# A change to a kernel

A Trainium2 kernel in Tile for eight cores. Each change is traced through the code before it is run; then its result is given, and at the end why.

## The reference

~~~python
import math
import jax, jax.numpy as jnp
from jax import lax
import numpy as np
D_MODEL = 2048
BATCH = 1
SEQ = 512
DEPTH = 1
CHUNK = 64
LEFT_CHUNKS = 8
BAND = LEFT_CHUNKS + 1
N_HEADS = 16
HEAD_DIM = 64
ATTN_WIDTH = N_HEADS * HEAD_DIM
MAX_REL = 128
POOL_WINDOWS = (2, 4, 8, 16)
N_POOL_GROUPS = len(POOL_WINDOWS)
POOL_WIDTH = D_MODEL // 2
POOL_GROUP = POOL_WIDTH // N_POOL_GROUPS
IN_WIDTH = 3 * ATTN_WIDTH + POOL_WIDTH + 2 * D_MODEL
D_FF = ((8 * D_MODEL + 3 * 256 - 1) // (3 * 256)) * 256
EPS = 1e-6
NEG_INF = -1e30
kernel_name = "hybrid_chunk_attn_pool_gated_block"
def rms_norm(x, g):
    xf = x.astype(jnp.float32)
    y = xf * lax.rsqrt(jnp.mean(xf * xf, axis=-1, keepdims=True) + EPS)
    return (y * g.astype(jnp.float32)).astype(x.dtype)
def chunked_rel_attention(q, k, v, rel_bias):
    B, S, _ = q.shape
    nc = S // CHUNK
    qc = q.reshape(B, nc, CHUNK, N_HEADS, HEAD_DIM)
    pad = ((0, 0), (LEFT_CHUNKS * CHUNK, 0), (0, 0))
    kp = jnp.pad(k, pad).reshape(B, nc + LEFT_CHUNKS, CHUNK, N_HEADS, HEAD_DIM)
    vp = jnp.pad(v, pad).reshape(B, nc + LEFT_CHUNKS, CHUNK, N_HEADS, HEAD_DIM)
    band_idx = jnp.arange(nc)[:, None] + jnp.arange(BAND)[None, :]
    kb = kp[:, band_idx].reshape(B, nc, BAND * CHUNK, N_HEADS, HEAD_DIM)
    vb = vp[:, band_idx].reshape(B, nc, BAND * CHUNK, N_HEADS, HEAD_DIM)
    scale = 1.0 / math.sqrt(HEAD_DIM)
    s = jnp.einsum('bnihd,bnjhd->bhnij', qc, kb).astype(jnp.float32) * scale
    i = jnp.arange(CHUNK)
    j = jnp.arange(BAND * CHUNK)
    dist = LEFT_CHUNKS * CHUNK + i[:, None] - j[None, :]
    rel_idx = jnp.clip(dist, -MAX_REL, MAX_REL) + MAX_REL
    bias = rel_bias.astype(jnp.float32)[:, rel_idx]
    key_pos = (jnp.arange(nc)[:, None] - LEFT_CHUNKS) * CHUNK + j[None, :]
    valid = key_pos >= 0
    s = s + bias[None, :, None]
    s = jnp.where(valid[None, None, :, None, :], s, NEG_INF)
    p = jax.nn.softmax(s, axis=-1).astype(v.dtype)
    o = jnp.einsum('bhnij,bnjhd->bnihd', p, vb)
    return o.reshape(B, S, ATTN_WIDTH)
def multiscale_pool(u, pool_w, pool_scale):
    B, S, _ = u.shape
    uf = u.astype(jnp.float32)
    cs = jnp.concatenate([jnp.zeros((B, 1, POOL_WIDTH), jnp.float32),
                          jnp.cumsum(uf, axis=1)], axis=1)
    t = jnp.arange(S)
    outs = []
    for g, w in enumerate(POOL_WINDOWS):
        sl = slice(g * POOL_GROUP, (g + 1) * POOL_GROUP)
        lo = jnp.maximum(t + 1 - w, 0)
        cnt = (t + 1 - lo).astype(jnp.float32)[None, :, None]
        mean = (cs[:, 1:, sl] - cs[:, lo, sl]) / cnt
        outs.append(mean - uf[..., sl])
    d = jnp.stack(outs, axis=2).astype(u.dtype)
    y = jnp.einsum('bsgc,gce->bsge', d, pool_w).reshape(B, S, POOL_WIDTH)
    return y * pool_scale
def swiglu(h, w_gate_up, w_down):
    gu = h @ w_gate_up
    gate, up = gu[..., :D_FF], gu[..., D_FF:]
    return (jax.nn.silu(gate) * up) @ w_down
def setup_float32(seed: int = 0) -> dict:
    key = jax.random.key(0)
    ks = jax.random.split(key, 16)
    f32 = jnp.float32
    def nrm(k, shape, fan_in):
        return jax.random.normal(k, shape, f32) * (fan_in ** -0.5)
    def gain(k, shape):
        return 1.0 + 0.02 * jax.random.normal(k, shape, f32)
    return {
        "x": jax.random.normal(ks[0], (BATCH, SEQ, D_MODEL), f32),
        "norm_mix": gain(ks[1], (DEPTH, D_MODEL)),
        "w_in": nrm(ks[2], (DEPTH, D_MODEL, IN_WIDTH), D_MODEL),
        "rel_bias": 0.1 * jax.random.normal(ks[3], (DEPTH, N_HEADS, 2 * MAX_REL + 1), f32),
        "pool_w": nrm(ks[4], (DEPTH, N_POOL_GROUPS, POOL_GROUP, POOL_GROUP), POOL_GROUP),
        "pool_scale": gain(ks[5], (DEPTH, POOL_WIDTH)),
        "w_branch_a": nrm(ks[6], (DEPTH, ATTN_WIDTH, D_MODEL), ATTN_WIDTH),
        "w_branch_b": nrm(ks[7], (DEPTH, POOL_WIDTH, D_MODEL), POOL_WIDTH),
        "w_out": nrm(ks[8], (DEPTH, D_MODEL, D_MODEL), D_MODEL),
        "norm_ffn": gain(ks[9], (DEPTH, D_MODEL)),
        "w_gate_up": nrm(ks[10], (DEPTH, D_MODEL, 2 * D_FF), D_MODEL),
        "w_down": nrm(ks[11], (DEPTH, D_FF, D_MODEL), D_FF),
        "norm_final": gain(ks[12], (D_MODEL,)),
    }
def reference_float32(x, norm_mix, w_in, rel_bias, pool_w, pool_scale, w_branch_a, w_branch_b,
              w_out, norm_ffn, w_gate_up, w_down, norm_final):
    a0 = 3 * ATTN_WIDTH
    a1 = a0 + POOL_WIDTH
    a2 = a1 + D_MODEL
    for l in range(DEPTH):
        h = rms_norm(x, norm_mix[l])
        z = h @ w_in[l]
        q = z[..., :ATTN_WIDTH]
        k = z[..., ATTN_WIDTH:2 * ATTN_WIDTH]
        v = z[..., 2 * ATTN_WIDTH:a0]
        u = z[..., a0:a1]
        gate_a = jax.nn.sigmoid(z[..., a1:a2])
        gate_b = jax.nn.sigmoid(z[..., a2:])
        y_a = chunked_rel_attention(q, k, v, rel_bias[l])
        y_b = multiscale_pool(u, pool_w[l], pool_scale[l])
        merged = gate_a * (y_a @ w_branch_a[l]) + gate_b * (y_b @ w_branch_b[l])
        x = x + merged @ w_out[l]
        x = x + swiglu(rms_norm(x, norm_ffn[l]), w_gate_up[l], w_down[l])
    return rms_norm(x, norm_final)
_drawn_inputs = setup_float32
def setup_float32(seed=0):
    import zlib
    import numpy as np
    out = dict(_drawn_inputs(seed))
    spreads = {}
    factors = {'norm_mix': 5.199,
     'rel_bias': 8.0,
     'pool_scale': 5.705,
     'norm_ffn': 14.193,
     'norm_final': 8.448}
    for name, (base, spread) in spreads.items():
        noise = np.random.default_rng([zlib.crc32(name.encode()), seed]).standard_normal(out[name].shape)
        drawn = base * np.exp(spread * noise) if base else spread * noise
        out[name] = __import__('jax').numpy.asarray(drawn.astype(out[name].dtype))
    for name, factor in factors.items():
        out[name] = (out[name] * factor).astype(out[name].dtype)
    return out
def setup_inputs():
    return {k: jnp.asarray(v).astype(jnp.bfloat16) for k, v in setup_float32(0).items()}
def reference(**inputs):
    out = reference_float32(**{k: v.astype(jnp.float32) for k, v in inputs.items()})
    return jax.tree.map(lambda v: v.astype(jnp.bfloat16), out)
~~~

## The kernel

This version passes the check below. Parts that the changes do not touch are left out, as marked.

~~~python
import math
from contextlib import ExitStack
import ml_dtypes
import numpy as np
import concourse.bass as bass
import concourse.tile as tile
from concourse import mybir
BF = mybir.dt.bfloat16
F32 = mybir.dt.float32
I32 = mybir.dt.int32
ACT = mybir.ActivationFunctionType
ALU = mybir.AluOpType
AX = mybir.AxisListType
ALL = ("core_a", "core_b", "hbm")
GROUPS = [list(range(8))]
D = 2048
S = 512
FF = 5632
FFC = 704
EPS = 1e-6
def input_shard_spec():
    return {
        "w_branch_a": (None, None, ALL),
        "w_branch_b": (None, None, ALL),
        "w_out": (None, None, ALL),
        "w_down": (None, None, ALL),
    }
# ... lines 28 to 40 left out
def kernel(tc, ins, outs):
# ... lines 42 to 47 left out
    pid = nc.partition_id(engines=[mybir.EngineType.SP])
    es = ExitStack()
    with es:
# ... lines 51 to 53 left out
        sp = es.enter_context(tc.sbuf_pool(name="sp", bufs=2))
        ps = es.enter_context(tc.psum_pool(name="ps", bufs=1))
        def mm_ps(nm="mm"):
            return ps.tile([128, 512], F32, tag="mm", bufs=6, name=nm)
        def tr_ps(nm="tr"):
            return ps.tile([128, 1024], BF, tag="tr", bufs=2, name=nm)
        anti_t = cp.tile([128, 128], BF, name="anti")
        anti = anti_t[:]
        ones_t = cp.tile([128, 2], BF, name="ones")
        ones = ones_t[:, 0:1]
        ident_t = cp.tile([128, 128], BF, name="ident")
# ... lines 65 to 68 left out
        wa = wp.tile([128, 8, 256], BF, name="wa")
        wc = wp.tile([128, 8, 256], BF, name="wc")
        wo = wp.tile([128, 16, 256], BF, name="wo")
        wgu = wp.tile([128, 16, 2 * FFC], BF, name="wgu")
        mall = [rp.tile([128, 8, 520], BF, name=f"mall{h}") for h in range(2)]
        xall = [rp.tile([128, 8, 516], BF, name=f"xall{h}") for h in range(2)]
        yall = xall
        ypay = [rp.tile([128, 512], BF, name=f"ypay{h}") for h in range(2)]
        mpay = [rp.tile([128, 512], BF, name=f"mpay{h}") for h in range(2)]
        xpay = [rp.tile([128, 516], BF, name=f"xpay{h}") for h in range(2)]
        Rb = cp.tile([128, 512], F32, name="Rb")
        R2b = cp.tile([128, 512], F32, name="R2b")
        rcol = cp.tile([128, 4], F32, name="rcol")
        tg = cp.tile([128, 2, 4, 256], BF, name="tg")
        x1 = [cp.tile([128, 2, 256], BF, name=f"x1_{h}") for h in range(2)]
        aT = [cp.tile([128, 6, 256], BF, name=f"aT{h}") for h in range(2)]
        gv = cp.tile([16, 128], BF, name="gv")
        gv2 = cp.tile([10, 128], BF, name="gv2")
        gT = cp.tile([128, 26], F32, name="gT")
        gfin = cp.tile([128, 256], BF, name="gfin")
        gmix, psc, gffn = gT[:, 0:16], gT[:, 16:24], gT[:, 24:26]
        mhalf = cp.tile([128, 2], F32, name="mhalf")
# ... lines 91 to 95 left out
        warm = cp.tile([128, 512], BF, name="warm")
        nc.vector.memset(warm[:], 1.0)
        s1 = es.enter_context(ExitStack())
        s1p = s1.enter_context(tc.sbuf_pool(name="s1p", bufs=1))
        xT = s1p.tile([128, 16, 512], BF, name="xT")
        win = s1p.tile([128, 16, 1024], BF, name="win")
        qk = s1p.tile([128, 2, 512], BF, name="qk")
        vu = s1p.tile([128, 4, 256], BF, name="vu")
        han = s1p.tile([128, 2, 2, 128], BF, name="han")
        band = s1p.tile([128, 3, 128], BF, name="band")
        pwT = s1p.tile([128, 2, 1024], BF, name="pwT")
        xo = cp.tile([128, 2, 512], BF, name="xo")
        rbx = ypay[1][0:2, :]
        rfar = s1p.tile([2, 1], F32, name="rfar")
        sqj = wc[:].rearrange("p k n -> p (k n)")
        xr = [s1p.tile([128, 2048], BF, name=f"xr{t}", tag="xr", bufs=2) for t in range(4)]
        wb = s1p.tile([128, 8, 256], BF, name="wb")
        dp = es.enter_context(tc.tile_pool(name="dp", bufs=1, space=bass.MemoryType.DRAM))
        rbd = dp.tile([2, 512], BF, name="rbd")
        ld = nc.sync.dma_start
        lda = nc.scalar.dma_start
        def wcols(k0, n, ks=slice(0, 16)):
            return w_in[128 * ks.start:128 * ks.stop, bass.ds(pid * n + k0, n)].rearrange("(k p) n -> p k n", p=128)
        def loads_a():
            lda(out=gv[:], in_=ins["norm_mix"][0].rearrange("(k p) -> k p", p=128))
            for c in (0, 1024):
                ld(out=xr[0][:, c:c + 1024], in_=x[0:128, c:c + 1024])
            ld(out=xr[1][:], in_=x[128:256, :])
            ld(out=rbx[:, 0:257], in_=rb[bass.ds(pid * 2, 2), :])
            for k in range(0, 16, 4):
                ld(out=win[:, k:k + 4, 512:768], in_=wcols(4096, 256, slice(k, k + 4)))
            for k in range(0, 16, 8):
                ld(out=win[:, k:k + 8, 768:1024], in_=wcols(6144, 256, slice(k, k + 8)))
        def loads_b():
            nc.vector.tensor_copy(rfar[:], rbx[:, 256:257])
            nc.vector.tensor_scalar(rbx[:, 0:257], rbx[:, 0:257], rfar[:], 8.0, op0=ALU.subtract, op1=ALU.mult)
            nc.vector.memset(rbx[:, 257:512], 0.0)
            ld(out=rbd[:], in_=rbx)
            ld(out=win[:, :, 0:128], in_=wcols(0, 128))
            src = rbd[0:1, 1:129]
            for h in range(2):
                ld(out=han[:, h], in_=bass.AP(tensor=src.tensor, offset=src.offset + 512 * h, ap=[[1, 128], [128, 2], [1, 128]]))
            for k in range(0, 16, 8):
                ld(out=win[:, k:k + 8, 128:256], in_=wcols(1024, 128, slice(k, k + 8)))
            for b in range(2):
                nc.sync.dma_start_transpose(out=xT[:, 8 * b:8 * b + 8, 256:512], in_=x[256:512, 1024 * b:1024 * b + 1024])
            for n, c0 in enumerate((2048, 3072)):
                ld(out=win[:, :, 256 + n * 128:384 + n * 128], in_=wcols(c0, 128))
            ld(out=xr[2][:], in_=x[256:384, :])
            ld(out=xr[3][:], in_=x[384:512, :])
            ld(out=band[:], in_=band_d[bass.ds((pid // 2) * 128, 128), :].rearrange("p (a t) -> p a t", a=3))
            ld(out=wb[:], in_=ins["w_branch_b"][0].rearrange("(k p) n -> p k n", p=128))
            nc.sync.dma_start_transpose(out=pwT[:], in_=ins["pool_w"][0].rearrange("g c e -> (g c) e"))
            nc.sync.dma_start_transpose(out=xo[:], in_=x[:, bass.ds(pid * 256, 256)])
            ld(out=gv2[0:8, :], in_=ins["pool_scale"][0].rearrange("(k p) -> k p", p=128))
            ld(out=gv2[8:10, :], in_=ins["norm_ffn"][0, bass.ds(pid * 256, 256)].rearrange("(k p) -> k p", p=128))
            ld(out=wa[:], in_=ins["w_branch_a"][0].rearrange("(k p) n -> p k n", p=128))
        wguv = ins["w_gate_up"][0]
        def load_gu(pieces):
            for c0, f0, w, k0, k1 in pieces:
                nc.gpsimd.memset(wgu[0:1, k0:k0 + 1, c0:c0 + 1], 0.0)
            for c0, f0, w, k0, k1 in pieces:
                ld(out=wgu[:, k0:k1, c0:c0 + w],
                   in_=wguv[k0 * 128:k1 * 128, bass.ds(pid * FFC + f0, w)].rearrange("(k p) n -> p k n", p=128))
        GA = [(0, 0, 704, k, k + 4) for k in range(0, 16, 4)]
        UP = [(768, FF, 640, k, k + 4) for k in range(0, 16, 4)]
        UL = [(704, FF + 640, 64, 0, 16)]
        mm = nc.tensor.matmul
        def rstd(dst, ss):
            nc.vector.tensor_scalar(dst, ss, 1.0 / D, EPS, op0=ALU.mult, op1=ALU.add)
            nc.gpsimd.tensor_tensor(dst, dst, mhalf[:, 0:dst.shape[-1]], ALU.pow)
        def rows_rep(cols):
            rxs = []
            for c in cols:
                hi = sp.tile([128, 128], BF, name="rxh", bufs=4)
                lo = sp.tile([128, 128], BF, name="rxl", bufs=4)
                nc.vector.tensor_copy(hi[:], c.to_broadcast([128, 128]))
                nc.vector.tensor_tensor(lo[:], c.to_broadcast([128, 128]), hi[:], ALU.subtract)
                rxs.append((hi, lo))
            return rxs
        def rows_bcast(dst, rxs):
            p = mm_ps("rbc")
            for i, (hi, lo) in enumerate(rxs):
                for n, rx in enumerate((hi, lo)):
                    mm(p[:, 128 * i:128 * (i + 1)], lhsT=rx[:], rhs=ident, start=(n == 0), stop=(n == 1))
            nc.vector.tensor_copy(dst, p[:, 0:256])
        def bc3(ap2, n):
            return ap2.unsqueeze(1).to_broadcast([128, n, ap2.shape[-1]])
        def warmup():
            p = mm_ps("warm")
            for _ in range(7):
                mm(p[:], lhsT=warm[:, 0:128], rhs=warm[:], start=True, stop=True)
        def gains(c0, gv):
            n = gv.shape[0]
            p = tr_ps("gtr")
            nc.tensor.transpose(p[:, 0:n], gv[:], ident[0:n, 0:n])
            nc.vector.tensor_copy(gT[:, c0:c0 + n], p[:, 0:n])
        def xpose(t, b):
            p = ps.tile([128, 1024], BF, tag="mm", bufs=6, name="xtr")
            for j in range(8):
                k = 8 * b + j
                nc.tensor.transpose(p[:, 128 * j:128 * (j + 1)], xr[t][:, 128 * k:128 * (k + 1)], ident)
            return p
        def xpose_dve(p, t, b, j):
            k = 8 * b + j
            g = gmix[:, k:k + 4].unsqueeze(2).to_broadcast([128, 4, 128])
            nc.vector.tensor_tensor(xT[:, k:k + 4, 128 * t:128 * (t + 1)],
                                    p[:, 128 * j:128 * j + 512].rearrange("p (k t) -> p k t", k=4), g, ALU.mult)
        def xpose_act(p, t, b):
            for j in range(8):
                k = 8 * b + j
                nc.scalar.activation(xT[:, k, 128 * t:128 * (t + 1)], p[:, 128 * j:128 * j + 128], ACT.Copy,
                                     scale=gmix[:, k:k + 1])
        def xstat(t):
            ss = sp.tile([128, 1], F32, name="ss", bufs=4)
            nc.scalar.activation(sqj, xr[t][:], ACT.Square, accum_out=ss[:])
            return ss
        def xstat_dve(t, i, s2):
            xv = xr[t][:, 1024 * i:1024 * i + 1024]
            nc.vector.scalar_tensor_tensor(aT[i][:, 0:4, :].rearrange("p j t -> p (j t)"), xv, 1.0, xv,
                                           op0=ALU.mult, op1=ALU.mult, accum_out=s2[:, i:i + 1])
            if i == 1:
                nc.vector.tensor_tensor(s2[:, 0:1], s2[:, 0:1], s2[:, 1:2], ALU.add)
        def rcols(t, ss):
            rstd(rcol[:, t:t + 1], ss[:, 0:1])
        def rb_half(hf):
            rows_bcast(Rb[:, 256 * hf:256 * hf + 256], rows_rep([rcol[:, 2 * hf + i:2 * hf + i + 1] for i in range(2)]))
        def proj(p, hf, c0, m, ks=range(16)):
            tk = slice(256 * hf, 256 * hf + 256)
            for k in ks:
                mm(p[:, 256 * m:256 * m + 256], lhsT=win[:, k, c0 + 128 * m:c0 + 128 * m + 128], rhs=xT[:, k, tk],
                   start=(k == 0), stop=(k == 15))
        def qk_evac(p, hf):
            tk = slice(256 * hf, 256 * hf + 256)
            if hf == 1:
                for m in range(2):
                    nc.vector.tensor_tensor(qk[:, m, tk], p[m][:, 0:256], Rb[:, tk], ALU.mult)
                return
            nc.vector.tensor_tensor(qk[:, :, tk], p[:].rearrange("p (m t) -> p m t", m=2), bc3(Rb[:, tk], 2), ALU.mult)
        def vu_mm(t, ks=range(16), p=None):
            p = p or mm_ps("vup")
            for k in ks:
                mm(p[:, 0:256], lhsT=xT[:, k, 128 * t:128 * t + 128], rhs=win[:, k, 256:512], start=(k == 0), stop=(k == 15))
            if ks[-1] == 15:
                nc.scalar.activation(vu[:, t, :], p[:, 0:256], ACT.Copy, scale=rcol[:, t:t + 1])
            return p
        def gate_mm(hf, ab, m, ks=range(16), p=None):
            p = p or mm_ps("gp")
            tk = slice(256 * hf, 256 * hf + 256)
            for k in ks:
                c0 = 512 + 256 * ab + 128 * m
                mm(p[:, 0:256], lhsT=win[:, k, c0:c0 + 128], rhs=xT[:, k, tk], start=(k == 0), stop=(k == 15))
            return p
        def gate_evac(p, hf, ab, m):
            z = sp.tile([128, 256], F32, name="zg0", tag="zf")
            nc.vector.tensor_tensor(z[:], p[:, 0:256], Rb[:, 256 * hf:256 * hf + 256], ALU.mult)
            nc.scalar.activation(tg[:, hf, 2 * ab + m, :], z[:], ACT.Tanh, scale=0.5)
        Ps, PTs = {}, {}
        def scores(t):
            scores_b(t, scores_a(t))
        def scores_a(t):
            P = Ps[t] = s1p.tile([128, 2, 512], BF, name="P", bufs=2)
            nk = 128 * (t + 1)
            sps, sms = [], []
            for h in range(2):
                s = mm_ps("sp")
                sps.append(s)
                hp = slice(64 * h, 64 * h + 64)
                mm(s[:, 0:nk], lhsT=qk[hp, 0, 128 * t:128 * t + 128], rhs=qk[hp, 1, 0:nk], start=True, stop=False)
            for h in range(2):
                s = sps[h]
                if t >= 1:
                    mm(s[:, nk - 256:nk - 128], lhsT=han[:, h, 1, :], rhs=anti, start=False, stop=False)
                mm(s[:, nk - 128:nk], lhsT=han[:, h, 0, :], rhs=anti, start=False, stop=True)
                mx = sp.tile([128, 1], F32, name="mx")
                nc.vector.tensor_reduce(mx[:], s[:, 0:nk], AX.X, ALU.max)
                nb = sp.tile([128, 1], F32, name="nb")
                nc.vector.tensor_scalar(nb[:], mx[:], -0.125, None, op0=ALU.mult)
                sm = sp.tile([128, 1], F32, name="sm", bufs=4)
                nc.scalar.activation(P[:, h, 0:nk], s[:, 0:nk], ACT.Exp, bias=nb[:], scale=0.125, accum_out=sm[:])
                sms.append(sm)
            return sms
        def scores_b(t, sms):
            P = Ps[t]
            nk = 128 * (t + 1)
            for h in range(2):
                rs = sp.tile([128, 1], F32, name="rs")
                nc.vector.reciprocal(rs[:], sms[h][:])
                nc.vector.tensor_scalar(P[:, h, 0:nk], P[:, h, 0:nk], rs[:], None, op0=ALU.mult)
        def ptrans(t):
            P = Ps[t]
            nk = 128 * (t + 1)
            pt = tr_ps("ptr")
            for h in range(2):
                for j in range(t + 1):
                    nc.tensor.transpose(pt[:, 512 * h + 128 * j:512 * h + 128 * j + 128], P[:, h, 128 * j:128 * j + 128], ident)
            PT = PTs[t] = s1p.tile([128, 2, 512], BF, name="PT", bufs=2)
            nc.vector.tensor_copy(PT[:, :, 0:nk], pt[:].rearrange("p (h k) -> p h k", h=2)[:, :, 0:nk])
        def y_ps():
            return mm_ps("yp"), ps.tile([128, 512], F32, tag="tr", bufs=2, name="yq")
        def pv(yp, t):
            PT = PTs[t]
            ya, yb = yp
            c = slice(128 * (t % 2), 128 * (t % 2) + 128)
            cu = slice(256 + c.start, 256 + c.stop)
            mm(ya[:, cu], lhsT=vu[:, t, 128:256], rhs=band[:, 0 if t == 0 else 1, :], start=True, stop=(t == 0))
            if t >= 1:
                mm(ya[:, cu], lhsT=vu[:, t - 1, 128:256], rhs=band[:, 2, :], start=False, stop=True)
            for j in range(t + 1):
                for h, y in enumerate((ya, yb)):
                    mm(y[64 * h:64 * h + 64, c], lhsT=vu[:, j, 64 * h:64 * h + 64],
                       rhs=PT[:, h, 128 * j:128 * j + 128], start=(j == 0), stop=(j == t))
        def y_evac(yp, hf):
            ya, yb = yp
            nc.scalar.activation(ypay[hf][0:64, :], ya[0:64, :], ACT.Copy)
            nc.vector.tensor_copy(ypay[hf][64:128, 0:256], yb[64:128, 0:256])
            nc.scalar.activation(ypay[hf][64:128, 256:512], ya[64:128, 256:512], ACT.Copy)
        def fold_scale(ks):
            for k in ks:
                if k < 5:
                    nc.vector.tensor_scalar(wb[:, k, :], wb[:, k, :], psc[:, k:k + 1], None, op0=ALU.mult)
                else:
                    nc.scalar.activation(wb[:, k, :], wb[:, k, :], ACT.Copy, scale=psc[:, k:k + 1])
        def gain_half(hf, b):
            tk = slice(256 * hf, 256 * hf + 256)
            for k in range(8 * b, 8 * b + 8):
                nc.vector.tensor_scalar(xT[:, k, tk], xT[:, k, tk], gmix[:, k:k + 1], None, op0=ALU.mult)
        def fold_mm(g):
            p = mm_ps("wcp")
            for a in range(2):
                for e in range(2):
                    mm(p[:, 256 * a:256 * a + 256], lhsT=pwT[:, e, 256 * g + 128 * a:256 * g + 128 * a + 128],
                       rhs=wb[:, 2 * g + e, :], start=(e == 0), stop=(e == 1))
            nc.scalar.activation(wc[:, 2 * g:2 * g + 2, :], p[:].rearrange("p (a n) -> p a n", a=2), ACT.Copy)
        def merge(hf, ms=(0, 1)):
            for m in ms:
                pa, pb = mm_ps("pa"), mm_ps("pb")
                for k in range(8):
                    mm(pa[:, 0:256], lhsT=wa[:, k, 128 * m:128 * m + 128], rhs=yall[hf][:, k, 0:256], start=(k == 0), stop=(k == 7))
                for k in range(8):
                    mm(pb[:, 0:256], lhsT=wc[:, k, 128 * m:128 * m + 128], rhs=yall[hf][:, k, 256:512], start=(k == 0), stop=(k == 7))
                t1 = sp.tile([128, 256], F32, name="t1", tag="zf")
                t2 = sp.tile([128, 256], F32, name="t2", tag="zf")
                nc.vector.scalar_tensor_tensor(t1[:], tg[:, hf, m, :], 1.0, pa[:, 0:256], op0=ALU.add, op1=ALU.mult)
                nc.vector.scalar_tensor_tensor(t2[:], tg[:, hf, 2 + m, :], 1.0, pb[:, 0:256], op0=ALU.add, op1=ALU.mult)
                nc.vector.tensor_tensor(mpay[hf][:, 256 * m:256 * m + 256], t1[:], t2[:], ALU.add)
        def wout(hf):
            sq = sp.tile([128, 2, 256], BF, name="sq1", bufs=1)
            for m in range(2):
                p = mm_ps("op")
                for k in range(16):
                    mm(p[:, 0:256], lhsT=wo[:, k, 128 * m:128 * m + 128],
                       rhs=mall[hf][:, k // 2, 256 * (k % 2):256 * (k % 2) + 256], start=(k == 0), stop=(k == 15))
                z = sp.tile([128, 256], F32, name="zx", tag="zf")
                nc.vector.scalar_tensor_tensor(z[:], p[:, 0:256], 0.5, xo[:, m, 256 * hf:256 * hf + 256], op0=ALU.mult, op1=ALU.add)
                nc.scalar.activation(sq[:, m, :], z[:], ACT.Square)
                nc.vector.tensor_scalar(xpay[hf][:, 256 * m:256 * m + 256], z[:], gffn[:, m:m + 1], None, op0=ALU.mult)
                nc.vector.tensor_copy(x1[hf][:, m, :], z[:])
            return sq
        def x_stats(hf, sq):
            p = mm_ps("ssp")
            for i in range(2):
                for m in range(2):
                    mm(p[:, i:i + 1], lhsT=sq[:, m, 128 * i:128 * i + 128], rhs=ones, start=(m == 0), stop=(m == 1))
            nc.vector.tensor_copy(xpay[hf][:, 512:516].bitcast(F32), p[:, 0:2])
        def ffn_rows(hf):
            ss = sp.tile([128, 2], F32, name="ss2")
            nc.vector.tensor_reduce(ss[:], xall[hf][:, :, 512:516].bitcast(F32).rearrange("p r t -> p t r"), AX.X, ALU.add)
            r2 = sp.tile([128, 2], F32, name="r2")
            rstd(r2[:], ss[:])
            return rows_rep([r2[:, i:i + 1] for i in range(2)])
        def ffn_bcast(hf, r2):
            rows_bcast(R2b[:, 256 * hf:256 * hf + 256], r2)
        def gu_mm(hf, p, c, c0):
            for k in range(16):
                mm(p[:, c:c + 256], lhsT=wgu[:, k, c0:c0 + 128], rhs=xall[hf][:, k // 2, 256 * (k % 2):256 * (k % 2) + 256],
                   start=(k == 0), stop=(k == 15))
        def gu_last_mm(hf):
            p = mm_ps("gup")
            gu_mm(hf, p, 0, 640)
            return p
        def gu_last_evac(hf, p):
            tk = slice(256 * hf, 256 * hf + 256)
            z = sp.tile([128, 256], F32, name="zf5", tag="zf")
            nc.vector.tensor_tensor(z[:], p[:, 0:256], R2b[:, tk], ALU.mult)
            s = sp.tile([128, 256], F32, name="sf5", tag="sf")
            nc.scalar.activation(s[64:128, :], z[0:64, :], ACT.Silu)
            nc.vector.tensor_tensor(aT[hf][64:128, 5, :], s[64:128, :], z[64:128, :], ALU.mult)
        def gu_part(hf, j, p, gu):
            gu_mm(hf, p, 256 * gu, gu * 768 + 128 * j)
        def gu_tile_mm(hf, j):
            p = mm_ps("gup")
            for gu in range(2):
                gu_part(hf, j, p, gu)
            return p
        def gu_tile_evac(hf, j, p):
            tk = slice(256 * hf, 256 * hf + 256)
            z = sp.tile([128, 2, 256], F32, name="zf")
            nc.vector.tensor_tensor(z[:], p[:].rearrange("p (m t) -> p m t", m=2), bc3(R2b[:, tk], 2), ALU.mult)
            s = sp.tile([128, 256], F32, name="sf")
            nc.scalar.activation(s[:], z[:, 0, :], ACT.Silu)
            nc.vector.tensor_tensor(aT[hf][:, j, :], s[:], z[:, 1, :], ALU.mult)
        def gu_tile(hf, j):
            gu_tile_evac(hf, j, gu_tile_mm(hf, j))
        MAN = {mybir.EngineType.PE, mybir.EngineType.Pool, mybir.EngineType.Activation, mybir.EngineType.SP}
        with tc.manual_schedule(engines=MAN | {mybir.EngineType.DVE}):
            nc.scalar.activation(mpay[0][:, 0:1], warm[:, 0:1], ACT.Copy)
            loads_a()
            warmup()
            gains(0, gv)
            px = {}
            for t in range(2):
# ... lines 408 to 411 left out
                    xpose_dve(px[t, 0], t, 0, j)
            for t in range(2):
                xpose_act(px[t, 1], t, 1)
            loads_b()
            for t in range(2):
                rcols(t, xstat(t))
            gp = []
            for ab in range(2):
                pp = [mm_ps("gp") for m in range(2)]
                ks = 4 if ab == 0 else 8
                for k in range(0, 16, ks):
                    for m in range(2):
                        for kk in range(k, k + ks):
                            c0 = 512 + 256 * ab + 128 * m
                            mm(pp[m][:, 0:256], lhsT=win[:, kk, c0:c0 + 128], rhs=xT[:, kk, 0:256], start=(kk == 0), stop=(kk == 15))
                gp.append(pp)
            rb_half(0)
            for ab in range(2):
                for m in range(2):
                    gate_evac(gp[ab][m], 0, ab, m)
            for h in range(2):
                nc.vector.memset(han[0:64, h, 0, 0:64], -1e30)
            p = mm_ps("qkp")
            for m in range(2):
                proj(p, 0, 0, m)
            gain_half(1, 0)
            qk_evac(p, 0)
            gain_half(1, 1)
            pqk = [mm_ps("qkp") for m in range(2)]
            for b in range(2):
                for k in range(8 * b, 8 * b + 8):
                    for m in range(2):
                        mm(pqk[m][:, 0:256], lhsT=win[:, k, 128 * m:128 * m + 128], rhs=xT[:, k, 256:512], start=(k == 0), stop=(k == 15))
                if b == 0:
                    scores(0)
                    scores(1)
        with tc.collective(replica_groups=GROUPS, sems=6,
                           shared_outs=[b[:] for b in (*mall, *xall)]) as cc:
            def bcast(i, dst, src, c0, c1):
                return cc.remote_dma_broadcast_einops(dst[:, :, c0:c1].bitcast(I32), src[:, c0:c1].bitcast(I32), remote_sem=cc.sems[i],
                                                      repeat="R p f -> S p R f")
            def landed(i, inc, dst):
                cc.wait_inc(cc.sems[i], inc, acquire=[dst[:]])
            with tc.manual_schedule(engines=MAN | {mybir.EngineType.DVE}):
                pg = [gate_mm(1, 0, m) for m in range(2)]
                ss2 = xstat(2)
                ss3 = sp.tile([128, 2], F32, name="ss3", bufs=1)
                vu_mm(0)
                ptrans(0)
                xstat_dve(3, 0, ss3)
                rcols(2, ss2)
                vu1 = vu_mm(1, range(8))
                ptrans(1)
                xstat_dve(3, 1, ss3)
                rcols(3, ss3)
                vu_mm(1, range(8, 16), vu1)
                yp = y_ps()
                pv(yp, 0)
                pv(yp, 1)
                y_evac(yp, 0)
                rr = rows_rep([rcol[:, i:i + 1] for i in (2, 3)])
                gains(16, gv2)
                inc = bcast(0, yall[0], ypay[0], 0, 512)
                landed(0, inc, yall[0])
                nc.gpsimd.memset(wo[0:1, 0:1, 0:1], 0.0)
                ld(out=wo[:], in_=ins["w_out"][0].rearrange("(k p) n -> p k n", p=128))
                load_gu(UL + GA[:1])
                vu_mm(2)
                rows_bcast(Rb[:, 256:512], rr)
                fold_scale((0, 1, 5, 6, 7))
                qk_evac(pqk, 1)
                vu_mm(3)
                fold_scale((2, 3, 4))
                for m in range(2):
                    gate_evac(pg[m], 1, 0, m)
                scores(2)
                for g in range(4):
                    fold_mm(g)
                sms = scores_a(3)
                merge(0, (0,))
                scores_b(3, sms)
                inc = bcast(2, mall[0], mpay[0], 0, 256)
                merge(0, (1,))
                inc += bcast(2, mall[0], mpay[0], 256, 512)
                landed(2, inc, mall[0])
                load_gu(GA[1:3])
                p = gate_mm(1, 1, 0, range(7))
                ptrans(2)
                p = gate_mm(1, 1, 0, range(7, 16), p)
# ... lines 501 to 508 left out
                sq = wout(0)
                inc = bcast(4, xall[0], xpay[0], 0, 256)
                p = gate_mm(1, 1, 1, range(9))
                x_stats(0, sq)
# ... lines 513 to 521 left out
                landed(3, inc, mall[1])
                load_gu(UP[1:])
                ld(out=gfin[:], in_=ins["norm_final"][bass.ds(pid * 256, 256)].unsqueeze(0).to_broadcast([128, 256]))
                s1.close()
                s2p = es.enter_context(tc.sbuf_pool(name="s2p", bufs=1, reuse_waits="tile"))
                wdn = s2p.tile([128, 44, 256], BF, name="wdn")
                actall = [s2p.tile([128, 8, 1280], BF, name=f"actall{h}") for h in range(2)]
                hx = [s2p.tile([128, 8, 256], BF, name=f"hx{h}") for h in range(2)]
                xfp = [s2p.tile([128, 260], BF, name=f"xfp{t}") for t in range(4)]
                xw = [258, 258, 258, 260]
                xf = [mall[t % 2][:, :, 258 * (t // 2):258 * (t // 2) + xw[t]] for t in range(4)]
                r2 = ffn_rows(0)
                pl = gu_last_mm(0)
                pg = [mm_ps("gup") for j in range(2)]
                for j in range(2):
                    gu_part(0, j, pg[j], 0)
                ffn_bcast(0, r2)
                gu_last_evac(0, pl)
                sq = wout(1)
                gu_part(0, 0, pg[0], 1)
                gu_tile_evac(0, 0, pg[0])
                x_stats(1, sq)
                inc = bcast(5, xall[1], xpay[1], 0, 516)
                landed(5, inc, xall[1])
                nc.gpsimd.memset(wdn[0:1, 0:41:8, 0:1], 0.0)
                nc.gpsimd.memset(wdn[64:65, 40:41, 0:1], 0.0)
                wdv = ins["w_down"][0]
                wd5 = wdv.rearrange("(c r) n -> r c n", c=8)
                for j in range(5):
                    ld(out=wdn[:, 8 * j:8 * j + 8, :], in_=wd5[128 * j:128 * j + 128, :, :])
                for e in range(2):
                    ld(out=wdn[64 * e:64 * e + 64, 40:44, :], in_=wd5[640:704, e::2, :])
                gu_part(0, 1, pg[1], 1)
                gu_tile_evac(0, 1, pg[1])
        def down_mm(t, c0, w):
            hf, i = t // 2, t % 2
            p = mm_ps("dn")
            tk = slice(128 * i, 128 * i + 128)
            for j in range(6):
                for c in range(8 if j < 5 else 4):
                    if j < 5:
                        lt = actall[hf][:, c, 256 * j + 128 * i:256 * j + 128 * i + 128]
                    else:
                        lt = hx[hf][:, 2 * c, tk]
                    mm(p[:, 0:w], lhsT=lt, rhs=wdn[:, 8 * j + c, c0:c0 + w], start=(j == 0 and c == 0), stop=(j == 5 and c == 3))
                if j == 0:
                    for m in range(2):
                        a, b = max(c0, 128 * m), min(c0 + w, 128 * m + 128)
                        if a < b:
                            mm(p[:, a - c0:b - c0], lhsT=x1[hf][:, m, tk], rhs=ident[:, a - 128 * m:b - 128 * m], start=False, stop=False)
            return p
        def down_evac(t, p, c0, w, s, eps):
            ss = xfp[t][:, s:s + 2].bitcast(F32)
            x2 = s2p.tile([128, 256], F32, name="x2", bufs=2)
            sj = s2p.tile([128, 256], BF, name="sqf", bufs=2)
            nc.vector.tensor_copy(x2[:, 0:w], p[:, 0:w])
            nc.vector.tensor_tensor(xfp[t][:, c0:c0 + w], p[:, 0:w], gfin[:, c0:c0 + w], ALU.mult)
            nc.vector.scalar_tensor_tensor(sj[:, 0:w], x2[:, 0:w], 1.0 / D, x2[:, 0:w], op0=ALU.mult, op1=ALU.mult, accum_out=ss)
            if eps:
                nc.vector.tensor_scalar(ss, ss, EPS / 8, None, op0=ALU.add)
        with tc.collective(replica_groups=GROUPS, sems=8,
                           shared_outs=[b[:] for b in (*actall, *hx, *mall)]) as cc:
            def send_act(hf, i):
                return cc.remote_dma_broadcast_einops(actall[hf][:, :, 512 * i:min(512 * i + 512, 1280)],
                                                      aT[hf][:, 2 * i:min(2 * i + 2, 5), :].rearrange("p j t -> p (j t)"),
                                                      remote_sem=cc.sems[hf], repeat="R p f -> S p R f")
            def send_last(hf):
                inc = cc.remote_dma_broadcast_einops(hx[hf][0:64, :, :], aT[hf][64:128, 5, :], remote_sem=cc.sems[2 + hf],
                                                     repeat="R p f -> S p R f")
                cc.wait_inc(cc.sems[2 + hf], inc, acquire=[hx[hf][:]])
                ld(out=hx[hf][64:128, 0::2, :], in_=hx[hf][0:64, 1::2, :])
            def send(t, c0, c1, acc=0):
                inc = cc.remote_dma_broadcast_einops(xf[t][:, :, c0:c1].bitcast(I32), xfp[t][:, c0:c1].bitcast(I32), remote_sem=cc.sems[4 + t],
                                                     repeat="R p f -> S p R f")
                if c1 == xw[t]:
                    cc.wait_inc(cc.sems[4 + t], inc + acc, acquire=[xf[t]])
                return inc
            def token_scale(t):
                r = sp.tile([128, 1], F32, name="rf")
                nc.vector.tensor_reduce(r[:], xf[t][:, :, 256:xw[t]].bitcast(F32), AX.XY, ALU.add)
                nc.vector.reciprocal(r[:], r[:])
                nc.scalar.activation(r[:], r[:], ACT.Sqrt)
                return r
            def store(t, r):
                o = xall[t % 2][:].rearrange("p r n -> p (r n)")[:, 2048 * (t // 2):2048 * (t // 2) + 2048]
                r0 = 0
                for i, n in enumerate((2, 2, 2, 2) if t == 3 else (4, 4)):
                    oh = o[:, 256 * r0:256 * (r0 + n)]
                    nc.vector.tensor_scalar(oh.rearrange("p (r n) -> p r n", r=n), xf[t][:, r0:r0 + n, 0:256], r[:], None, op0=ALU.mult)
                    (nc.sync, nc.scalar)[i % 2].dma_start(out=out[128 * t:128 * t + 128, 256 * r0:256 * (r0 + n)], in_=oh)
                    r0 += n
            with tc.manual_schedule(engines=MAN):
                send_last(0)
                inc = send_act(0, 0)
                for j in (2, 3):
                    gu_tile(0, j)
                r2 = ffn_rows(1)
                inc += send_act(0, 1)
                gu_tile(0, 4)
                inc += send_act(0, 2)
                cc.wait_inc(cc.sems[0], inc, acquire=[actall[0][:]])
                pl = gu_last_mm(1)
                ffn_bcast(1, r2)
                gu_last_evac(1, pl)
                send_last(1)
                inc = 0
                for i in range(3):
                    for j in range(2 * i, min(2 * i + 2, 5)):
                        gu_tile(1, j)
                    inc += send_act(1, i)
                cc.wait_inc(cc.sems[1], inc, acquire=[actall[1][:]])
            with tc.manual_schedule(engines={mybir.EngineType.PE, mybir.EngineType.Pool, mybir.EngineType.DVE,
# ... lines 634 to 651 left out
~~~

## The check

Each version is built for the chip and then run in the instruction-level simulator with its race detector on. The run must end, and the outputs must be finite and agree with the reference within bounds. A version can fail by a data race, a semaphore race, a deadlock, NaN or inf, wrong values, a read of memory that it has not written, or a refusal by the build. The simulator fills memory that was never written with NaN and refuses most reads of bytes that still belong to an earlier tile. Tile gives a tile its slot at its first write; tiles of one tag take their slots in the order in which the code first writes them, while other ready work may be reordered; a deadlock over slots is found when the kernel is built.

## Change 1, to the kernel above

~~~diff
--- before.py
+++ after.py
@@ -108,7 +108,10 @@
         rbx = ypay[1][0:2, :]
         rfar = s1p.tile([2, 1], F32, name="rfar")
         sqj = wc[:].rearrange("p k n -> p (k n)")
-        xr = [s1p.tile([128, 2048], BF, name=f"xr{t}", tag="xr", bufs=2) for t in range(4)]
+        xrr = s1p.tile([128, 2, 2048], BF, name="xrr")
+        xr = [xrr[:, t, :] for t in range(2)]
+        raw = xrr[:].rearrange("p b (k t) -> p (b k) t", k=8)
+        sqT = (wc, wa)
         wb = s1p.tile([128, 8, 256], BF, name="wb")
         dp = es.enter_context(tc.tile_pool(name="dp", bufs=1, space=bass.MemoryType.DRAM))
         rbd = dp.tile([2, 512], BF, name="rbd")
@@ -120,7 +123,7 @@
             lda(out=gv[:], in_=ins["norm_mix"][0].rearrange("(k p) -> k p", p=128))
             for c in (0, 1024):
                 ld(out=xr[0][:, c:c + 1024], in_=x[0:128, c:c + 1024])
-            ld(out=xr[1][:], in_=x[128:256, :])
+            ld(out=xr[1], in_=x[128:256, :])
             ld(out=rbx[:, 0:257], in_=rb[bass.ds(pid * 2, 2), :])
             for k in range(0, 16, 4):
                 ld(out=win[:, k:k + 4, 512:768], in_=wcols(4096, 256, slice(k, k + 4)))
@@ -138,17 +141,15 @@
             for k in range(0, 16, 8):
                 ld(out=win[:, k:k + 8, 128:256], in_=wcols(1024, 128, slice(k, k + 8)))
             for b in range(2):
-                nc.sync.dma_start_transpose(out=xT[:, 8 * b:8 * b + 8, 256:512], in_=x[256:512, 1024 * b:1024 * b + 1024])
+                nc.sync.dma_start_transpose(out=raw[:, 8 * b:8 * b + 8, :], in_=x[256:512, 1024 * b:1024 * b + 1024])
             for n, c0 in enumerate((2048, 3072)):
                 ld(out=win[:, :, 256 + n * 128:384 + n * 128], in_=wcols(c0, 128))
-            ld(out=xr[2][:], in_=x[256:384, :])
-            ld(out=xr[3][:], in_=x[384:512, :])
+            ld(out=gv2[0:8, :], in_=ins["pool_scale"][0].rearrange("(k p) -> k p", p=128))
+            ld(out=gv2[8:10, :], in_=ins["norm_ffn"][0, bass.ds(pid * 256, 256)].rearrange("(k p) -> k p", p=128))
             ld(out=band[:], in_=band_d[bass.ds((pid // 2) * 128, 128), :].rearrange("p (a t) -> p a t", a=3))
-            ld(out=wb[:], in_=ins["w_branch_b"][0].rearrange("(k p) n -> p k n", p=128))
             nc.sync.dma_start_transpose(out=pwT[:], in_=ins["pool_w"][0].rearrange("g c e -> (g c) e"))
             nc.sync.dma_start_transpose(out=xo[:], in_=x[:, bass.ds(pid * 256, 256)])
-            ld(out=gv2[0:8, :], in_=ins["pool_scale"][0].rearrange("(k p) -> k p", p=128))
-            ld(out=gv2[8:10, :], in_=ins["norm_ffn"][0, bass.ds(pid * 256, 256)].rearrange("(k p) -> k p", p=128))
+            ld(out=wb[:], in_=ins["w_branch_b"][0].rearrange("(k p) n -> p k n", p=128))
             ld(out=wa[:], in_=ins["w_branch_a"][0].rearrange("(k p) n -> p k n", p=128))
         wguv = ins["w_gate_up"][0]
         def load_gu(pieces):
@@ -158,8 +159,7 @@
                 ld(out=wgu[:, k0:k1, c0:c0 + w],
                    in_=wguv[k0 * 128:k1 * 128, bass.ds(pid * FFC + f0, w)].rearrange("(k p) n -> p k n", p=128))
         GA = [(0, 0, 704, k, k + 4) for k in range(0, 16, 4)]
-        UP = [(768, FF, 640, k, k + 4) for k in range(0, 16, 4)]
-        UL = [(704, FF + 640, 64, 0, 16)]
+        UP = [(704, FF, 704, k, k + 4) for k in range(0, 16, 4)]
         mm = nc.tensor.matmul
         def rstd(dst, ss):
             nc.vector.tensor_scalar(dst, ss, 1.0 / D, EPS, op0=ALU.mult, op1=ALU.add)
@@ -208,16 +208,18 @@
                                      scale=gmix[:, k:k + 1])
         def xstat(t):
             ss = sp.tile([128, 1], F32, name="ss", bufs=4)
-            nc.scalar.activation(sqj, xr[t][:], ACT.Square, accum_out=ss[:])
+            nc.scalar.activation(sqj, xr[t], ACT.Square, accum_out=ss[:])
             return ss
-        def xstat_dve(t, i, s2):
-            xv = xr[t][:, 1024 * i:1024 * i + 1024]
-            nc.vector.scalar_tensor_tensor(aT[i][:, 0:4, :].rearrange("p j t -> p (j t)"), xv, 1.0, xv,
-                                           op0=ALU.mult, op1=ALU.mult, accum_out=s2[:, i:i + 1])
-            if i == 1:
-                nc.vector.tensor_tensor(s2[:, 0:1], s2[:, 0:1], s2[:, 1:2], ALU.add)
+        def squares(b):
+            nc.scalar.activation(sqT[b][:], raw[:, 8 * b:8 * b + 8, :], ACT.Square)
+        def stats_mm():
+            p = mm_ps("st")
+            for i in range(2):
+                for k in range(16):
+                    mm(p[:, i:i + 1], lhsT=sqT[k // 8][:, k % 8, 128 * i:128 * i + 128], rhs=ones, start=(k == 0), stop=(k == 15))
+            return p
         def rcols(t, ss):
-            rstd(rcol[:, t:t + 1], ss[:, 0:1])
+            rstd(rcol[:, t:t + ss.shape[-1]], ss)
         def rb_half(hf):
             rows_bcast(Rb[:, 256 * hf:256 * hf + 256], rows_rep([rcol[:, 2 * hf + i:2 * hf + i + 1] for i in range(2)]))
         def proj(p, hf, c0, m, ks=range(16)):
@@ -319,7 +321,7 @@
         def gain_half(hf, b):
             tk = slice(256 * hf, 256 * hf + 256)
             for k in range(8 * b, 8 * b + 8):
-                nc.vector.tensor_scalar(xT[:, k, tk], xT[:, k, tk], gmix[:, k:k + 1], None, op0=ALU.mult)
+                nc.vector.tensor_scalar(xT[:, k, tk], raw[:, k, :], gmix[:, k:k + 1], None, op0=ALU.mult)
         def fold_mm(g):
             p = mm_ps("wcp")
             for a in range(2):
@@ -371,18 +373,23 @@
                 mm(p[:, c:c + 256], lhsT=wgu[:, k, c0:c0 + 128], rhs=xall[hf][:, k // 2, 256 * (k % 2):256 * (k % 2) + 256],
                    start=(k == 0), stop=(k == 15))
         def gu_last_mm(hf):
-            p = mm_ps("gup")
-            gu_mm(hf, p, 0, 640)
-            return p
-        def gu_last_evac(hf, p):
+            pp = [mm_ps("gup") for a in range(2)]
+            for k in range(16):
+                for a in range(2):
+                    mm(pp[a][64 * a:64 * a + 64, 0:256], lhsT=wgu[:, k, FFC * a + 640:FFC * a + 704],
+                       rhs=xall[hf][:, k // 2, 256 * (k % 2):256 * (k % 2) + 256], start=(k == 0), stop=(k == 15))
+            return pp
+        def gu_last_evac(hf, pp):
             tk = slice(256 * hf, 256 * hf + 256)
             z = sp.tile([128, 256], F32, name="zf5", tag="zf")
-            nc.vector.tensor_tensor(z[:], p[:, 0:256], R2b[:, tk], ALU.mult)
+            for a in range(2):
+                r = slice(64 * a, 64 * a + 64)
+                nc.vector.tensor_tensor(z[r, :], pp[a][r, 0:256], R2b[r, tk], ALU.mult)
             s = sp.tile([128, 256], F32, name="sf5", tag="sf")
             nc.scalar.activation(s[64:128, :], z[0:64, :], ACT.Silu)
             nc.vector.tensor_tensor(aT[hf][64:128, 5, :], s[64:128, :], z[64:128, :], ALU.mult)
         def gu_part(hf, j, p, gu):
-            gu_mm(hf, p, 256 * gu, gu * 768 + 128 * j)
+            gu_mm(hf, p, 256 * gu, gu * FFC + 128 * j)
         def gu_tile_mm(hf, j):
             p = mm_ps("gup")
             for gu in range(2):
@@ -414,7 +421,7 @@
                 xpose_act(px[t, 1], t, 1)
             loads_b()
             for t in range(2):
-                rcols(t, xstat(t))
+                rcols(t, xstat(t)[:])
             gp = []
             for ab in range(2):
                 pp = [mm_ps("gp") for m in range(2)]
@@ -435,7 +442,9 @@
             for m in range(2):
                 proj(p, 0, 0, m)
             gain_half(1, 0)
+            squares(0)
             qk_evac(p, 0)
+            squares(1)
             gain_half(1, 1)
             pqk = [mm_ps("qkp") for m in range(2)]
             for b in range(2):
@@ -444,7 +453,11 @@
                         mm(pqk[m][:, 0:256], lhsT=win[:, k, 128 * m:128 * m + 128], rhs=xT[:, k, 256:512], start=(k == 0), stop=(k == 15))
                 if b == 0:
                     scores(0)
-                    scores(1)
+                    sms = scores_a(1)
+            pst = stats_mm()
+            rcols(2, pst[:, 0:2])
+            scores_b(1, sms)
+            rr = rows_rep([rcol[:, i:i + 1] for i in (2, 3)])
         with tc.collective(replica_groups=GROUPS, sems=6,
                            shared_outs=[b[:] for b in (*mall, *xall)]) as cc:
             def bcast(i, dst, src, c0, c1):
@@ -454,36 +467,29 @@
                 cc.wait_inc(cc.sems[i], inc, acquire=[dst[:]])
             with tc.manual_schedule(engines=MAN | {mybir.EngineType.DVE}):
                 pg = [gate_mm(1, 0, m) for m in range(2)]
-                ss2 = xstat(2)
-                ss3 = sp.tile([128, 2], F32, name="ss3", bufs=1)
                 vu_mm(0)
                 ptrans(0)
-                xstat_dve(3, 0, ss3)
-                rcols(2, ss2)
                 vu1 = vu_mm(1, range(8))
                 ptrans(1)
-                xstat_dve(3, 1, ss3)
-                rcols(3, ss3)
+                rows_bcast(Rb[:, 256:512], rr)
                 vu_mm(1, range(8, 16), vu1)
+                qk_evac(pqk, 1)
+                gains(16, gv2)
+                vu2 = vu_mm(2, range(5))
                 yp = y_ps()
                 pv(yp, 0)
                 pv(yp, 1)
                 y_evac(yp, 0)
-                rr = rows_rep([rcol[:, i:i + 1] for i in (2, 3)])
-                gains(16, gv2)
                 inc = bcast(0, yall[0], ypay[0], 0, 512)
                 landed(0, inc, yall[0])
                 nc.gpsimd.memset(wo[0:1, 0:1, 0:1], 0.0)
                 ld(out=wo[:], in_=ins["w_out"][0].rearrange("(k p) n -> p k n", p=128))
-                load_gu(UL + GA[:1])
-                vu_mm(2)
-                rows_bcast(Rb[:, 256:512], rr)
-                fold_scale((0, 1, 5, 6, 7))
-                qk_evac(pqk, 1)
-                vu_mm(3)
-                fold_scale((2, 3, 4))
+                load_gu(GA[:2])
                 for m in range(2):
                     gate_evac(pg[m], 1, 0, m)
+                fold_scale(range(8))
+                vu_mm(2, range(5, 16), vu2)
+                vu_mm(3)
                 scores(2)
                 for g in range(4):
                     fold_mm(g)
@@ -494,7 +500,7 @@
                 merge(0, (1,))
                 inc += bcast(2, mall[0], mpay[0], 256, 512)
                 landed(2, inc, mall[0])
-                load_gu(GA[1:3])
+                load_gu(GA[2:3])
                 p = gate_mm(1, 1, 0, range(7))
                 ptrans(2)
                 p = gate_mm(1, 1, 0, range(7, 16), p)
@@ -531,12 +537,10 @@
                 xw = [258, 258, 258, 260]
                 xf = [mall[t % 2][:, :, 258 * (t // 2):258 * (t // 2) + xw[t]] for t in range(4)]
                 r2 = ffn_rows(0)
-                pl = gu_last_mm(0)
-                pg = [mm_ps("gup") for j in range(2)]
-                for j in range(2):
+                pg = [mm_ps("gup") for j in range(3)]
+                for j in range(3):
                     gu_part(0, j, pg[j], 0)
                 ffn_bcast(0, r2)
-                gu_last_evac(0, pl)
                 sq = wout(1)
                 gu_part(0, 0, pg[0], 1)
                 gu_tile_evac(0, 0, pg[0])
@@ -551,8 +555,9 @@
                     ld(out=wdn[:, 8 * j:8 * j + 8, :], in_=wd5[128 * j:128 * j + 128, :, :])
                 for e in range(2):
                     ld(out=wdn[64 * e:64 * e + 64, 40:44, :], in_=wd5[640:704, e::2, :])
-                gu_part(0, 1, pg[1], 1)
-                gu_tile_evac(0, 1, pg[1])
+                for j in range(1, 3):
+                    gu_part(0, j, pg[j], 1)
+                    gu_tile_evac(0, j, pg[j])
         def down_mm(t, c0, w):
             hf, i = t // 2, t % 2
             p = mm_ps("dn")
@@ -611,10 +616,10 @@
                     (nc.sync, nc.scalar)[i % 2].dma_start(out=out[128 * t:128 * t + 128, 256 * r0:256 * (r0 + n)], in_=oh)
                     r0 += n
             with tc.manual_schedule(engines=MAN):
+                inc = send_act(0, 0)
+                gu_last_evac(0, gu_last_mm(0))
                 send_last(0)
-                inc = send_act(0, 0)
-                for j in (2, 3):
-                    gu_tile(0, j)
+                gu_tile(0, 3)
                 r2 = ffn_rows(1)
                 inc += send_act(0, 1)
                 gu_tile(0, 4)
~~~

### Trace

1. Inventory of the hunks, in order.
 - `xrr` [128, 2, 2048] BF replaces the two-slot tag `xr`. `xr[0]` and `xr[1]` become views of it, `raw` is a [128, 16, 256] view of the same bytes, and `sqT = (wc, wa)` names scratch.
 - `loads_a` drops a `[:]`.
 - `loads_b` sends the two transposing DMAs into `raw` instead of `xT`, drops the loads of `xr[2]` and `xr[3]`, and reorders `gv2` and `wb`.
 - `UP` becomes four pieces of 704 columns at 704; `UL` goes.
 - `xstat_dve` goes; `squares(b)` and `stats_mm` come in; `rcols` takes a width.
 - `gain_half` reads `raw` and writes `xT`.
 - `gu_last_mm` uses two PSUM tiles of 64 rows each; `gu_last_evac` and `gu_part` follow.
 - The first schedule gains `squares(0)`, `squares(1)`, `stats_mm`, a split `scores(1)` and an early `rr`.
 - The first collective loses the old statistics, moves `rows_bcast`, `qk_evac` and `gains`, splits `vu_mm(2)`, and regroups `load_gu`.
 - The FFN start uses three `pg` tiles; the last gate/up tile moves into the second collective.

2. Shapes of the views. `"p b (k t) -> p (b k) t"` with k=8 gives t=256; b steps 2048 elements and k steps 256, so eight k fill one b exactly. `raw[:, 0:8, :]` is the bytes of `xr[0]`, and `raw[:, 8:16, :]` those of `xr[1]`. Space: the old tag took 2 x 4096 bytes per partition and `xrr` takes 8192. The size is the same.

3. Who reads `xr[0]` and `xr[1]` after they are overwritten? The traced order is the `xpose` and `xpose_act` calls, then `loads_b()`, then `for t in range(2): rcols(t, xstat(t)[:])`. Inside `loads_b` stands `dma_start_transpose(out=raw[:, 8 * b:8 * b + 8, :], ...)`. `xstat(0)` reads `xr[0]` with ACT.Square after that write has been traced. Formerly `xr[2]` was a separate tile, so its DMA had to wait for the release of `xr[0]`, including the later `xstat(0)`. With one tile, Tile records write then read, so `xstat(0)` waits for the transposing DMA and sees its data.

4. What `xstat(0)` then computes. Partition p of `xr[0]` holds x[256+t, 128k+p] for k = 0..7 and t = 0..255: 2048 values of a feature across other tokens. `ss` should be the sum of squares of token p. Both are near 2048 for normal inputs, with a spread of about 64 each, so the ratio is off by some 4 percent and `rcol[:, 0:2]` by some 2 percent. The same holds for t=1 with `raw[:, 8:16]`. This is finite and ordered, but wrong. With `norm_mix` scaled by 5.199, the scores have a spread in the tens, so the softmax shifts visibly.

5. Does that order make a cycle? SP's transposing DMA waits for the PE transposes that read `xr`, which precede it; `xstat` on ACT waits for the DMA. Earlier entries on SP wait on the DVE's `rbx` work, which follows `xpose_dve`. None of these waits on `xstat`. No cycle appears here.

6. `sqT[1]` is `wa`. Who else writes `wa`? `loads_b` ends with `ld(out=wa[:], in_=ins["w_branch_a"]...)`. Then, in the same schedule, `squares(1)` runs `nc.scalar.activation(sqT[b][:], raw[:, 8 * b:8 * b + 8, :], ACT.Square)` into all of `wa`. `loads_b()` is called before `squares(1)`, so the ordered write-after-write makes the squares land last. No printed line loads `wa` again. `merge` then uses `lhsT=wa[:, k, 128 * m:128 * m + 128]`, which is x squared, mean near 1, instead of weights with a spread of 1/32.

7. Could an unseen line reload `wa`? Omitted lines 501 to 508 and 513 to 521 come after `merge(0, (0,))`, which already uses it in the first half. No printed line between `squares(1)` and that merge writes `wa`, and the regions between them are printed in full. The fault stands for tokens 0 to 255 at least. The effect: `pa` sums 1024 terms with weights near 1, so the attention branch is dozens of times too large.

8. `sqT[0]` is `wc`. It is scratch for `sqj` before, and `fold_mm` writes `wc` afterwards from `pwT` and `wb`, before `merge`. `stats_mm` reads it earlier. That use is harmless.

9. `stats_mm`: `lhsT` is [128, 128] of squares, `rhs=ones`, output columns 0 and 1 of one bank, the two groups one after the other, each with `start` at k=0. The Trainium skill's PSUM page says `first_mm` clears bits, not data, so the finished column 0 survives column 1's start. `rcols(2, pst[:, 0:2])` writes `rcol[:, 2:4]` with VectorE from PSUM, and the pow on GpSimd touches only SBUF. Closed.

10. Slots of tag `mm`, six of them. At the second `rows_bcast`, live are `pqk` (2), `pg` (2), `vu1` and the `rbc` tile: six, with `vup(0)` already evacuated by ScalarE. `qk_evac(pqk, 1)` needs only `Rb` and frees two before `vu2` and `ya`. At the FFN start there are three `pg`, one `rbc` and two `op`: six again, each later one freed by its own evacuation. No deadlock.

11. `gu_last_mm`: a=1 writes partitions 64..127 with M=64 in its own tile; a=0 writes 0..63. `gu_last_evac` reads exactly those rows, and fills both halves of `z` before Silu. `wgu` columns: `UP` covers 704..1407, and `FFC * a + 640` gives 640 and 1344, both inside. `send_act(0, 0)` needs tiles 0 and 1 of `aT[0]`, and tile 2 is made by `range(1, 3)`; 3 and 4 follow. `send_last(0)` follows its evacuation.

12. Weighing. Both faults are ordered by Tile's dependencies, so the race detector has nothing to report, and all values are finite. Step 6 is certain on every schedule and large: the branch weights of the attention path are replaced by squares of x. Step 3 adds a smaller error in the first half's norm. Forecast: the run ends and the outputs miss the reference.

Verdict before the run: it gives wrong values (chance of passing: 3 in 100).

### Result

The version gave wrong values.

~~~text
AssertionError: relative error 1.391152e+00 > 2e-2
assert 1.3911518425274652 < 0.02
~~~

## Trying a fix

Steps 3 and 6 found both faults. The relative error 1.391152e+00 against 2e-2 is one whole-output figure, so it cannot apportion them. `xstat` must precede the overwrite through `raw`; `squares(1)` needs scratch reloaded later, as `wo` is, unlike `wa`.

~~~diff
--- before.py
+++ after.py
@@ -112,5 +112,5 @@
         xr = [xrr[:, t, :] for t in range(2)]
         raw = xrr[:].rearrange("p b (k t) -> p (b k) t", k=8)
-        sqT = (wc, wa)
+        sqT = (wc[:], wo[:, 0:8, :])
         wb = s1p.tile([128, 8, 256], BF, name="wb")
         dp = es.enter_context(tc.tile_pool(name="dp", bufs=1, space=bass.MemoryType.DRAM))
@@ -212,5 +212,5 @@
             return ss
         def squares(b):
-            nc.scalar.activation(sqT[b][:], raw[:, 8 * b:8 * b + 8, :], ACT.Square)
+            nc.scalar.activation(sqT[b], raw[:, 8 * b:8 * b + 8, :], ACT.Square)
         def stats_mm():
             p = mm_ps("st")
@@ -420,7 +420,8 @@
             for t in range(2):
                 xpose_act(px[t, 1], t, 1)
+            xs = [xstat(t) for t in range(2)]
             loads_b()
             for t in range(2):
-                rcols(t, xstat(t)[:])
+                rcols(t, xs[t][:])
             gp = []
             for ab in range(2):
~~~

Both `xstat` calls now read token rows before the transposing DMAs, and `wa` keeps its weights. The load of `wo` follows `stats_mm` in program order, so it overwrites the squares before `wout`. ACT keeps its order, SP waits only for activations on loaded rows, and no tile is added. The remaining risk is a smaller numerical fault in the moved statistics or the split last gate/up tile, hidden by the large error; the recount finds none. Chance of passing: 88 in 100.

The patched version passed the check.

The run passed and confirms the two edits together; neither was run alone, and the patched version was not run on a chip. It cures both faults and keeps the change; as in change 1, each transposing DMA cannot overlap the `xstat` that reads the bytes it writes, now because the DMA waits for it. "SP waits only for activations on loaded rows" is false: those DMAs also wait for the PE transposes that read `xr`. "`xstat` must precede the overwrite" holds for shared bytes; a separate tile for `raw` would do too, if SBUF has room for it, which was not tried. "`squares(1)` needs scratch reloaded later" is stricter than the rule: any bytes whose present contents no later read needs, and that nothing else writes before `stats_mm` reads the squares, would do.

## Why change 1 failed

The deciding rule is Tile's: it orders write after write and read after write on one tile in the order in which the code writes them, so a read gets the last write before it and no race is reported. Before the change, `xr[2]` was a tile of its own that waited for the release of `xr[0]`, and the squares went to `wc` and `aT`, never to a buffer already holding loaded weights. A chip would compute the same wrong values, because the dependencies force this order there too.

The trace in hindsight. Step 6 decided it, with step 7 ruling out a reload before `merge`; steps 3 and 4 found the second fault. Step 12 ranked the `wa` fault as the larger, which the size of the error fits but no run isolates. The patched version has neither fault: the second half of the squares goes to `wo`, which is loaded later, and `ss` is taken before `loads_b()`.

Step 4 is loose in "2048 values of a feature across other tokens": by its own index `128k+p` with k = 0..7 they are eight features at 256 tokens each, which leaves its estimate unchanged. Step 10's two counts of six are right; the later `ssp` tile of `x_stats(1, sq)`, which it does not list, reuses a slot freed by an evacuation. The conclusion, no deadlock, holds: the first run ended with a value comparison.

To carry over. When a change borrows a weight buffer as scratch or merges rotating tiles into one, list every write and read of those bytes in code order, and check that the last write before each read is the intended one.
